# A change to a kernel

A Trainium2 kernel in raw Bass. Each change is traced through the code before it is run; then its result is given, and at the end why.

## The inputs

From the reference program:

~~~python
D_MODEL = 1024
BATCH = 1
SEQ = 512
DEPTH = 2
DEC_BATCH = 1
DEC_SEQ = 32
PAST_LEN = 512
CHUNK = 64
N_RET_HEADS = 4
RET_DK = 128
RET_DV = 256
RET_ROPE_THETA = 10000.0
N_DIFF_HEADS = 8
DIFF_HD = 64
DIFF_ROT = DIFF_HD // 4
ROPE_THETA = 500000.0
Q_BLOCK = 128
D_FF = 2816
CONV_W = 3
EPS = 1e-6
RET_QK = N_RET_HEADS * RET_DK
RET_V = N_RET_HEADS * RET_DV
DIFF_W = N_DIFF_HEADS * 2 * DIFF_HD
SPLITS = (RET_QK, RET_QK, RET_V, RET_V, DIFF_W, DIFF_W, DIFF_W, D_MODEL, D_MODEL)
IN_W = sum(SPLITS)
kernel_name = 'hybrid_retention_diffattn_streaming_step'
_drawn_inputs = setup_inputs
def setup_inputs(seed: int = 0) -> dict:
    key = jax.random.key(seed)
    ks = jax.random.split(key, 24)
    def nrm(k, shape, scale):
        return jax.random.normal(k, shape, jnp.float32) * scale
    return {
        'x_prompt': nrm(ks[0], (BATCH, SEQ, D_MODEL), 1.0),
        'x_sample': nrm(ks[1], (DEC_BATCH, DEC_SEQ, D_MODEL), 1.0),
        'cache_k': nrm(ks[2], (DEPTH, DEC_BATCH, PAST_LEN, N_DIFF_HEADS, 2 * DIFF_HD), 1.0),
        'cache_v': nrm(ks[3], (DEPTH, DEC_BATCH, PAST_LEN, N_DIFF_HEADS, 2 * DIFF_HD), 1.0),
        'state_ret': nrm(ks[4], (DEPTH, DEC_BATCH, N_RET_HEADS, RET_DK, RET_DV), 0.5),
        'state_conv': nrm(ks[5], (DEPTH, DEC_BATCH, CONV_W - 1, 2 * D_FF), 1.0),
        'norm1_g': 1.0 + nrm(ks[6], (DEPTH, D_MODEL), 0.05),
        'w_in': nrm(ks[7], (DEPTH, D_MODEL, IN_W), D_MODEL ** -0.5),
        'ret_norm_g': 1.0 + nrm(ks[8], (DEPTH, RET_DV), 0.05),
        'q_norm_g': 1.0 + nrm(ks[9], (DEPTH, DIFF_HD), 0.05),
        'k_norm_g': 1.0 + nrm(ks[10], (DEPTH, DIFF_HD), 0.05),
        'lambda_q1': nrm(ks[11], (DEPTH, DIFF_HD), 0.1),
        'lambda_k1': nrm(ks[12], (DEPTH, DIFF_HD), 0.1),
        'lambda_q2': nrm(ks[13], (DEPTH, DIFF_HD), 0.1),
        'lambda_k2': nrm(ks[14], (DEPTH, DIFF_HD), 0.1),
        'diff_norm_g': 1.0 + nrm(ks[15], (DEPTH, 2 * DIFF_HD), 0.05),
        'w_branch_a': nrm(ks[16], (DEPTH, RET_V, D_MODEL), RET_V ** -0.5),
        'w_branch_b': nrm(ks[17], (DEPTH, DIFF_W, D_MODEL), DIFF_W ** -0.5),
        'w_out': nrm(ks[18], (DEPTH, D_MODEL, D_MODEL), D_MODEL ** -0.5),
        'norm2_g': 1.0 + nrm(ks[19], (DEPTH, D_MODEL), 0.05),
        'w_up': nrm(ks[20], (DEPTH, D_MODEL, 2 * D_FF), D_MODEL ** -0.5),
        'conv_w': nrm(ks[21], (DEPTH, CONV_W, 2 * D_FF), CONV_W ** -0.5),
        'conv_b': nrm(ks[22], (DEPTH, 2 * D_FF), 0.02),
        'w_down': nrm(ks[23], (DEPTH, D_FF, D_MODEL), D_FF ** -0.5),
    }
def setup_inputs(seed=0):
    import zlib
    import numpy as np
    out = dict(_drawn_inputs(seed))
    spreads = {}
    factors = {'conv_b': 2.787}
    for name, (base, spread) in spreads.items():
        noise = np.random.default_rng([zlib.crc32(name.encode()), seed]).standard_normal(out[name].shape)
        drawn = base * np.exp(spread * noise) if base else spread * noise
        out[name] = __import__('jax').numpy.asarray(drawn.astype(out[name].dtype))
    for name, factor in factors.items():
        out[name] = (out[name] * factor).astype(out[name].dtype)
    return out
~~~

## The kernel

This version passes the check below. Parts that the changes do not touch are left out, as marked.

~~~python
from contextlib import ExitStack
import numpy as np
import concourse.bass as bass
from concourse import mybir
F32 = mybir.dt.float32
F32R = mybir.dt.float32r
ALU = mybir.AluOpType
ACT = mybir.ActivationFunctionType
AX = mybir.AxisListType.X
ds = bass.ds
P = 128
DEPTH = 2
# ... lines 13 to 17 left out
HALF = TOK // 2
NT = SEQ // P
TILES = NT + 1
ROWS = [P] * NT + [DEC]
RET_HEADS, RET_DK, RET_DV = 4, 128, 256
DIFF_HEADS, DIFF_HD, DIFF_ROT = 8, 64, 16
HW = 2 * DIFF_HD
# ... lines 25 to 28 left out
UC = 256
# ... lines 30 to 37 left out
ORDER = [("S", 1), ("D", 4), ("R", 1), ("M", 1), ("F", 1), ("G", 1)]
# ... lines 39 to 67 left out
class Counts:
# ... lines 69 to 79 left out
    def layer(self, sem):
        return sum(self.per.get(name, {}).get(sem, 0) * times for name, times in ORDER)
class Stream:
# ... lines 83 to 111 left out
    def at(self, sem, key=None, k=None):
        if k is None:
            k = self.known.keys[(self.phase, sem, key)] if self.known else 1
        k = max(k, self.waited.get(sem, k))
        self.waited[sem] = k
        if self.known is None:
            return self.handles(sem), 1
        c = self.known
        if self.phase == "P":
            return self.handles(sem), k
        value = c.per.get("P", {}).get(sem, 0) + k
        if self.phase == "end":
            return self.handles(sem), value + DEPTH * c.layer(sem)
        value += c.start(self.phase).get(sem, 0)
        if c.layer(sem):
            value = self.layer * c.layer(sem) + value
        each = c.per.get(self.phase, {}).get(sem, 0)
        if self.index is not None and each:
            value = self.index * each + value
        return self.handles(sem), value
    def own(self):
        sem, k = self.last or (self.step, self.here.get(self.step, 0))
        return self.at(sem, k=k)
    def up(self, sem, key=None, n=1):
        self.here[sem] = self.here.get(sem, 0) + n
        if key is not None and self.first():
            assert (self.phase, sem, key) not in self.seen.keys, (self.phase, sem, key)
            self.seen.keys[(self.phase, sem, key)] = self.here[sem]
        if n == 1:
            self.last = (sem, self.here[sem])
        return self.handles(sem), n
    def note(self, sem, key):
        if self.first():
            self.seen.keys[(self.phase, sem, key)] = self.here[sem]
    def prime(self, sem, n):
        self.e.sem_inc(self.handles(sem), n)
        self.here[sem] = self.here.get(sem, 0) + n
def program(nc, A, known):
# ... lines 150 to 152 left out
    with ctx:
        def sem(name):
# ... lines 155 to 178 left out
        at = 0
# ... lines 180 to 192 left out
        par = sb("par", [P, DEPTH, NVEC + 12 * FT + 2 * DIFF_HD])
# ... lines 194 to 202 left out
        ss = sb("ss", [P, 60])
        ms = sb("ms", [P, 60])
# ... lines 205 to 213 left out
        rawq = sb("rawq", [P, TILES, UC], F32, base)
        rk = rawq
        with ExitStack() as s:
# ... lines 217 to 230 left out
            sums = sb("sums", [P, 2, 2], F32, s)
# ... lines 232 to 250 left out
            up = sb("up", [P, 2, 2, GP + 2], F32, s)
# ... lines 252 to 257 left out
        BANK = dict(mm0=0, mm1=512, s0=1024, s0b=1536, s1=2048, s1b=2560, t=3072, o=3584)
        UP_BANKS = (("s0", "s1", "s0b", "s1b"), ("mm0", "mm1", "t", "o"))
        M_BANKS = ("mm0", "mm1", "t", "o")
        D_BANKS = dict(k=("mm0", "mm1", "o", "mm0", "t"), v=("mm1", "mm0", "mm1", "mm0", "o"))
        TILE_ORDER = (NT,) + tuple(range(NT))
        S_BANKS = ("o", "s0", "s1", "s0b", "s1b")
        def down_bank(n):
            return ("mm0", "mm1", "t")[(n + 2) % 3]
        def pv(bank, rows, n, off=0):
            return ps[0:rows, BANK[bank] + off:BANK[bank] + off + n]
        UNITS = dict(S=1, D=4, R=11, M=16, F=FB + KC, G=FB + KC)
        FIRST = dict(S=0, D=1, R=17, M=28, F=44, G=55)
        LEN = dict(S=[UNIT], D=[UNIT] * 4, R=[UNIT] * 11, M=[UNIT] * 16, F=[UNIT] * FB + [DU] * KC, G=[UNIT] * FB + [DU] * KC)
        def units(phase, l, i):
            def wide(k):
                return UNIT, A["w_units"][ds(l, 1), ds(k, 1), :, :].rearrange("a b p n -> p (a b n)")
            if phase == "D":
# ... lines 275 to 282 left out
        def slot(phase, j):
            return (j + (phase in ("D", "R", "G"))) % 2
# ... lines 285 to 293 left out
        def kv_store(S, e, l, i, name, buf):
            dst = A[f"new_{name}_prompt"][ds(l, 1), 0, :, ds(i * 2, 2), :].rearrange("a (c p) h d -> p (a c) h d", p=P)
            e.dma_start(dst, buf[:, 0:NT, :].rearrange("p c (h d) -> p c h d", h=2)).then_inc(*S.up("kv_out", (name, 0), n=16))
            dst = A[f"new_{name}_sample"][ds(l, 1), 0, :, ds(i * 2, 2), :].rearrange("a s h d -> s a h d")
            e.dma_start(dst, buf[0:DEC, NT:TILES, :].rearrange("p c (h d) -> p c h d", h=2)).then_inc(
                *S.up("kv_out", (name, 4), n=16))
        def sync_program(S):
            e = S.e
            def load_unit(phase, j, what):
                e.wait_ge(*S.at("w_ready", k=2 * j - 4))
                if phase == "D" and j == 1:
                    e.wait_ge(*S.at("mm_ready", k=-NT if S.index else 0))
                if phase == "D" and j > 1:
# ... lines 307 to 322 left out
            e.dma_start(prob[:, :, 0:4 * DIFF_HD], A["lambdas"]).then_inc(*S.up("lambdas", "in", n=16))
            for l in S.layers():
                for phase, _ in ORDER:
                    for i in S.bodies(phase):
# ... lines 327 to 332 left out
                        if phase == "D":
# ... lines 334 to 372 left out
            e.wait_ge(*S.at("st_out0", k=0))
            e.wait_ge(*S.at("st_out1", k=0))
            e.wait_ge(*S.at("cs_out", k=0))
            e.wait_ge(*S.at("w_ready", k=0))
        def pool_program(S):
            e = S.e
            def lo(phase, j, parts=(0, 1)):
                n = prep_len(phase, j)
                s = slot(phase, j)
                for part in parts:
                    a, b = part * n // 2, (part + 1) * n // 2
# ... lines 384 to 391 stand in the diff
                e.wait_ge(*S.at(f"dve_free_{bank}", "mean"))
                e.tensor_tensor(rs1[:, :], ms5[:, :], mhalf[:, 0:TILES], ALU.pow).then_inc(*S.up("rs_ready", "rstd"))
            S.prime("w_ready", 4)
            S.prime("pool_step", 1)
            e.memset(mhalf[:, :], -0.5).then_inc(*S.up("pool_step"))
            e.memset(one[:, :], 1.0).then_inc(*S.up("pool_step", "one"))
            lo("P", 0)
# ... lines 399 to 405 stand in the diff
                    e.memset(rawk[:, NT, :], 0.0).then_inc(*S.up("pool_step"))
                    e.memset(odif[:, NT, :], 0.0).then_inc(*S.up("pool_step"))
                    e.memset(nmax[:, :, :], 0.0).then_inc(*S.up("pool_step"))
# ... lines 409 to 418 stand in the diff
                for _ in S.bodies("R"):
                    for j in range(1, UNITS["R"] + 1):
                        lo("R", j)
                        if j % 3 == 2:
                            h = j // 3
                            e.wait_ge(*S.at("dve_step", ("ms", "ret", h)))
                            e.tensor_tensor(rsr[:, :], msr[:, :], mhalf[:, 0:TILES], ALU.pow).then_inc(*S.up("pool_step", ("rstd", "ret", h)))
                for _ in S.bodies("M"):
                    lo("M", 1)
                    lo("M", 2)
                    power(20, "dif0", 0)
                    power(20, "dif1", 20)
                    for j in range(3, 17):
                        lo("M", j)
                for _ in S.bodies("F"):
                    lo("F", 1)
                    norm_power("t")
                    for j in range(2, UNITS["F"] + 1):
                        lo("F", j)
                for _ in S.bodies("G"):
                    for j in range(1, UNITS["G"] + 1):
                        lo("G", j)
        def pe_program(S):
# ... lines 442 to 469 left out
            def t_tile(j, col, half, X, act=0, dve=0, bank=None, chunk=None, last=None, first=False):
# ... lines 471 to 474 left out
                for c in range(KC):
                    w0 = c * UC + col * P
                    hi, lo = (X[:, c, v, half * HALF:(half + 1) * HALF] for v in (0, 1))
# ... lines 478 to 483 left out
                    e.matmul(out, wh, lo, start=False, stop=False)
# ... lines 485 to 487 left out
            def stats(bank):
                acquire(bank, dve=2)
                e.wait_ge(*S.at("acc_ready", k=0))
                blocks = [(m, m * P, (m + 1) * P) for m in range(NT)] + [(NT, SEQ - DEC, TOK), (NT, SEQ, TOK)]
                for m, a, b in blocks:
                    ins = e.matmul(pv(bank, b - a, 1, m), acc[:, a:b], one[:, :], start=True, stop=True)
                ins.then_inc(*S.up("st_ready", "stats"))
# ... lines 495 to 511 left out
            def n_tile(j, m, X, act=0, dve=0, chunk=None, bank=None):
                bank = bank or mm_bank()
                acquire(bank, act, dve)
                if m < NT:
                    out = pv(bank, P, UC)
                    for c in range(KC):
                        hi, lo = (X[:, c, v, m * P:(m + 1) * P] for v in (0, 1))
# ... lines 519 to 525 left out
                        ins = e.matmul(out, lo, wh, start=False, stop=(c == KC - 1))
# ... lines 527 to 551 left out
            for _ in S.layers():
                for _ in S.bodies("S"):
                    start()
                    for c in range(KC):
                        weights(0, c)
                        for m in range(NT):
                            if m in (0, 2):
                                half_ready(c, m // 2)
                            out = pv(S_BANKS[m], P, UC)
                            hi, lo = (hl1[:, c, v, m * P:(m + 1) * P] for v in (0, 1))
                            wh, wl = (w[:, 0, c * UC:(c + 1) * UC] for w in (whi, wlo))
                            e.matmul(out, hi, wh, start=(c == 0), stop=False)
                            e.matmul(out, hi, wl, start=False, stop=False)
# ... lines 565 to 573 stand in the diff
                    n_unit(0, hl1, banks=D_BANKS["k"])
                    def cached_keys(hh):
                        e.wait_ge(*S.at(f"cache_k{hh}", "in"))
                        acquire("t", act=1)
                        for c in range(NT):
# ... lines 579 to 585 stand in the diff
                                feature_transposes(lambda m: rawq[0:ROWS[m], m, hh * P:(hh + 1) * P], f"s{hh}", ("q", hh), 1, 0)
                    n_unit(1, hl1, after=queries, banks=D_BANKS["v"])
                    cached_keys(0)
                    filled = [0, None]
                    def fill(n):
                        for kind, t, c in FILL[filled[0]:filled[0] + n]:
                            u = 2 if kind == "g" else 3
                            if kind == "s":
                                raw_here(u)
                            elif t == 0:
                                weights(u, c)
                            if c == 0 or kind == "s":
                                filled[1] = mm_bank()
                                acquire(filled[1], act=1, dve=int(kind == "s"))
                            bank, s = filled[1], slot("D", u)
                            if kind == "g":
                                out = pv(bank, P, HALF)
                                w0 = c * UC + (t // 2) * P
                                hi, lo = (hl1[:, c, v, (t % 2) * HALF:(t % 2 + 1) * HALF] for v in (0, 1))
                                wh, wl = whi[:, s, w0:w0 + P], wlo[:, s, w0:w0 + P]
                                e.matmul(out, wh, hi, start=(c == 0), stop=False)
                                e.matmul(out, wh, lo, start=False, stop=False)
                                ins = e.matmul(out, wl, hi, start=False, stop=(c == KC - 1))
                                keys = [("T", 2, t // 2, t % 2)] + ([("end", 2)] if t == 3 else [])
                            elif kind == "q":
                                out = pv(bank, P, UC)
                                hi, lo = (hl1[:, c, v, t * P:(t + 1) * P] for v in (0, 1))
# ... lines 613 to 615 left out
                                ins = e.matmul(out, lo, wh, start=False, stop=(c == KC - 1))
# ... lines 617 to 629 left out
                    def scores(n):
                        hh, ib = steps[n]
                        bank = f"s{n % 2}"
                        if ib < NT:
# ... lines 634 to 640 left out
                            for c in range(2):
                                rows = slice(c * DIFF_HD, (c + 1) * DIFF_HD)
# ... lines 643 to 764 left out
                for _ in S.bodies("M"):
# ... lines 766 to 779 left out
                    def ret_ready(c, half):
                        if c == 0:
                            e.wait_ge(*S.at("dve_free_s1", ("lo", "ret", KC - 3)))
                        if c == KC - 2:
                            e.wait_ge(*S.at("dve_free_s0", ("lo", "ret", KC - 2)))
                        if c == KC - 1:
                            e.wait_ge(*S.at("dve_free_s1", ("lo", "ret", KC - 1)))
# ... lines 787 to 793 left out
                    def dif_ready(c, half):
                        if c == 0:
                            e.wait_ge(*S.at("dve_free_s1", ("lo", "dif", KC - 3)))
                        if c == KC - 2:
                            e.wait_ge(*S.at("dve_free_s0", ("lo", "dif", KC - 2)))
                        if c == KC - 1:
                            e.wait_ge(*S.at("dve_free_s1", ("lo", "dif", KC - 1)))
                    for u in range(4):
                        t_unit(8 + u, hl1, dve=1, chunk=dif_ready if u == 0 else None)
                    def merged(c, half):
                        if c == 0:
                            e.wait_ge(*S.at("dve_step", ("lo", "mer", 10, 3)))
                        if c >= KC - 2:
                            e.wait_ge(*S.at("dve_step", ("lo", "mer", 11, 2 * (c - KC + 2) + half)))
                    for u in range(4):
                        t_unit(12 + u, hl2, dve=1, chunk=merged if u == 0 else None)
                def feed_forward(phase):
                    start()
                    for j in range(FB):
                        for t in range(4):
                            t_tile(j, 1 - t // 2, t % 2, hl1, dve=1 + t % 2, bank=UP_BANKS[j % 2][t], last=(t == 3), first=(t == 0),
                                   chunk=half_ready if phase == "F" and j == 0 and t < 2 else None)
                            if phase == "F" and j == 0 and t == 0:
                                stats("t")
                            if phase == "F" and j == 0 and t == 2:
                                spread("mm0", "mm1")
# ... lines 820 to 825 left out
                    def down(u, half, k0, k1):
                        n = 2 * u + half
                        s = slot(phase, FB + u)
                        a, width = half * HALF, HALF + 2 * half
                        out = pv(down_bank(n), P, width)
                        if k0 == 0:
                            acquire(down_bank(n), dve=1 + half)
                        for k in range(k0, k1):
# ... lines 834 to 836 left out
                            hi, lo = (act[:, k, v, a:a + width] for v in (0, 1))
                            e.matmul(out, wh, hi, start=(k == 0), stop=False)
                            e.matmul(out, wh, lo, start=False, stop=False)
# ... lines 840 to 872 left out
        def act_program(S):
# ... lines 874 to 935 left out
            for l in S.layers():
                for _ in S.bodies("S"):
# ... lines 938 to 940 left out
                    for m in range(NT):
                        e.wait_ge(*S.at("mm_ready", ("N", 0, m)))
                        e.activation(rawq[:, m, :], pv(S_BANKS[m], P, UC), ACT.Copy, scale=rs1[:, m:m + 1]).then_inc(
# ... lines 944 to 947 left out
                for p in S.bodies("D"):
                    def square(buf, name):
                        e.wait_ge(*S.own())
                        e.activation(prob[:, :, :].rearrange("p a b -> p (a b)")[:, 0:TILES * UC],
                                     buf[:, :, :].rearrange("p a b -> p (a b)"), ACT.Square).then_inc(
                                         *S.up("act_step", key=("sq", name)))
                    for s in ("dve_step", "dve_free_o", "kv_out", "o_ready", "t_ready", "dve_free_mm1", "dve_free_s1b",
                              "act_free_mm0", "act_free_mm1", "act_free_t", "act_free_o", "act_free_s0", "act_free_s1"):
                        e.wait_ge(*S.at(s, k=0))
                    square(rawq, "q")
                    prev = None
# ... lines 959 to 965 stand in the diff
                        for m in TILE_ORDER:
                            bank = D_BANKS[name][m]
                            if m == 0 and u == 0:
                                hi("D", 1, 0)
                                hi("D", 1, 1)
                            if m < NT:
                                e.wait_ge(*S.at("mm_ready", ("N", u, m)))
                                e.activation(buf[:, m, :], pv(bank, P, UC), ACT.Copy, scale=rs1[:, m:m + 1]).then_inc(
                                    *S.up(f"act_free_{bank}", (name, m)))
# ... lines 975 to 981 stand in the diff
                                    e.activation(qdT[:, hh, :], pv(f"s{hh}", P, TOK), ACT.Copy,
                                                 scale=DIFF_HD ** -0.5).then_inc(*S.up(f"act_free_s{hh}", ("q", hh)))
                                for c in range(2):
                                    rows = slice(c * DIFF_HD, (c + 1) * DIFF_HD)
                                    e.wait_ge(*S.own())
                                    e.activation(qs[rows, :, c * DEC:(c + 1) * DEC], qdT[rows, :, SEQ:TOK], ACT.Copy).then_inc(
                                        *S.up("act_step", key=("qs", c)))
                    e.wait_ge(*S.at("t_ready", ("kc", 0)))
                    e.activation(kcT[:, :], pv("t", P, PAST), ACT.Copy).then_inc(*S.up("act_free_t", ("kc", 0)))
                    cache_load(S, e, l, p, 1, "k")
                    def take_filled(n):
                        for kind, tt in filled_at(n):
                            if (kind, tt) == ("g", 1):
                                hi("D", 3, 0)
                                hi("D", 3, 1)
                            if kind == "g":
# ... lines 998 to 1002 left out
                                if tt == 3:
                                    hi("D", 4, 0)
                                    hi("D", 4, 1)
                            elif kind == "q":
# ... lines 1007 to 1010 left out
                                e.activation(rawq[:, tt, :], pv(bank, P, UC), ACT.Copy, scale=rs1[:, tt:tt + 1]).then_inc(
                                    *S.up(f"act_free_{bank}", ("q'", tt)))
                            else:
                                rest_copy("mm1", ("N", 3, NT), prev)
                    steps = [(hh, ib) for hh in range(2) for ib in range(TILES)]
                    def exps(n):
# ... lines 1017 to 1022 left out
                        if ib < NT:
                            k = (ib + 1) * P
                            for c in range(2):
                                src = pv(f"s{b}", P, k, c * 512)
                                dst = prob[:, b, c * 512:c * 512 + k]
                                i = e.activation(dst, src, ACT.Exp, bias=nmax[:, b, c:c + 1], accum_out=sums[:, b, c:c + 1])
# ... lines 1029 to 1032 left out
                        else:
                            e.activation(prob[0:2 * DEC, b, 0:TOK], pv(f"s{b}", 2 * DEC, TOK), ACT.Exp,
                                            bias=nmax[0:2 * DEC, b, 0:1], accum_out=sums[0:2 * DEC, b, 0:1]).then_inc(
# ... lines 1036 to 1086 left out
                for _ in S.bodies("R"):
# ... lines 1088 to 1098 left out
                    for hh in range(RET_HEADS):
                        for u, buf in ((0, rk), (1, vr), (2, gs)):
                            if hh == 0 and u == 0:
                                continue
                            for m in TILE_ORDER:
# ... lines 1104 to 1118 left out
                                if m < NT:
# ... lines 1120 to 1124 left out
                                    else:
                                        e.activation(buf[:, m, :], pv(bank, P, UC), ACT.Copy, scale=rs1[:, m:m + 1]).then_inc(
# ... lines 1127 to 1315 left out
                            norm_square(c, part)
                for _ in S.bodies("F"):
                    feed_forward("F")
                for _ in S.bodies("G"):
                    feed_forward("G")
        def squares(S, e, hh, ib):
            r = ROWS[ib]
            bank = "to"[ib % 2]
            key = ("o", hh, ib) if ib < NT else ("os", hh)
            e.wait_ge(*S.at(f"dve_free_{bank}", key))
            e.wait_ge(*S.own())
            e.activation(acc[0:r, 0:RET_DV], pv(bank, r, RET_DV), ACT.Square, accum_out=ssr[0:r, ib, hh:hh + 1]).then_inc(
# ... lines 1328 to 1337 stand in the diff
                e.tensor_scalar(ms5[:, 0:NT], pv(bank, P, NT), 1.0 / D_MODEL, EPS, ALU.mult, ALU.add).then_inc(
                    *S.up(f"dve_free_{bank}"))
                e.tensor_scalar(ms5[0:2 * DEC, NT:TILES], pv(bank, 2 * DEC, 1, NT), 1.0 / D_MODEL, EPS, ALU.mult, ALU.add).then_inc(
                    *S.up(f"dve_free_{bank}", "mean"))
            def spread_copy(bank, scale):
                e.wait_ge(*S.at("s_ready", "spread"))
                e.wait_ge(*S.own())
                e.tensor_scalar(spread_rstd[:, :], pv(bank, P, TOK), scale, None, ALU.mult).then_inc(
                    *S.up(f"dve_free_{bank}", "spread"))
            def norm_lo(c, part, g):
                h = span(part)
                e.wait_ge(*S.at("h_hi", ("hi", c, part)))
                e.wait_ge(*S.own())
                e.scalar_tensor_tensor(out=hl1[:, c, 1, h], in0=x[:, c, h], scalar=g, in1=hl1[:, c, 0, h].bitcast(F32),
                                       op0=ALU.mult, op1=ALU.subtract).then_inc(*S.up("h_lo", ("lo", c, part)))
            def norm_sum(c, part):
                e.wait_ge(*S.at("sq_ready", ("sq", c, part)))
                e.wait_ge(*S.own())
                e.tensor_tensor(acc[:, :], acc[:, :], sq[:, c % 2, :], ALU.add).then_inc(*S.up("acc_ready", ("acc", c)))
            def normed_samples():
                e.wait_ge(*S.own())
                e.tensor_tensor(xs[:, :, :], hl1[:, :, 0, SEQ:TOK].bitcast(F32), hl1[:, :, 1, SEQ:TOK].bitcast(F32), ALU.add).then_inc(
                    *S.up("xs_ready", "xs"))
            def norm_behind(n, g, sums):
                if n == 2 * KC - 1:
                    norm_lo(KC - 1, 1, g(KC - 1))
                    if sums:
                        norm_sum(KC - 1, 1)
                elif n >= 2 and n % 2 == 0:
                    norm_lo(n // 2 - 1, None, g(n // 2 - 1))
                    if n > 2 and sums:
# ... lines 1369 to 1374 left out
            e.memset(ss[:, :], 1.0).then_inc(*S.up("dve_step"))
# ... lines 1376 to 1385 left out
            for l in range(DEPTH):
                v = prob[:, l, 0:4 * DIFF_HD].rearrange("p (a b) -> p a b", a=4)
                e.wait_ge(*S.own())
                e.tensor_tensor(v[:, 0:2, :], v[:, 0:2, :], v[:, 2:4, :], ALU.mult).then_inc(*S.up("dve_step"))
                e.wait_ge(*S.own())
                e.tensor_reduce(lam_sum[:, 2 * l:2 * l + 2], v[:, 0:2, :], AX, ALU.add).then_inc(*S.up("lam_ready"))
            for l in S.layers():
                def sample_sum(buf, bank, key, *name):
                    e.wait_ge(*S.at(f"act_free_{bank}", ("rest",) + key))
                    for g in (2, 3):
                        e.wait_ge(*S.own())
                        e.scalar_tensor_tensor(out=rest[:, :], in0=ps[g * DEC:(g + 1) * DEC, BANK[bank]:BANK[bank] + UC],
                                               scalar=rs1[0:DEC, NT:TILES], in1=rest[:, :], op0=ALU.mult, op1=ALU.add).then_inc(
                                                   *S.up("dve_step"))
                    e.wait_ge(*S.own())
                    e.scalar_tensor_tensor(out=buf, in0=pv(bank, DEC, UC), scalar=rs1[0:DEC, NT:TILES], in1=rest[:, 0:UC],
                                           op0=ALU.mult, op1=ALU.add).then_inc(*S.up(f"dve_free_{bank}", ("rest",) + name))
                def layer_lambda(l):
                    e.wait_ge(*S.at("tables", k=0))
                    e.wait_ge(*S.at("params", k=0))
                    e.wait_ge(*S.at("act_step", "lexp"))
                    e.wait_ge(*S.own())
                    e.tensor_tensor(lam[:, l:l + 1], lam_exp[:, 2 * l + 1:2 * l + 2], lam_exp[:, 2 * l:2 * l + 1], ALU.subtract).then_inc(
                        *S.up("dve_step"))
                    e.wait_ge(*S.own())
                    e.tensor_tensor(lam[:, l:l + 1], lam[:, l:l + 1], lamc[:, l:l + 1], ALU.subtract).then_inc(*S.up("dve_step"))
                    e.wait_ge(*S.own())
                    e.memset(sgn[0:DEC, l:l + 1], 1.0).then_inc(*S.up("dve_step"))
                    e.wait_ge(*S.own())
                    e.tensor_copy(sgn[DEC:2 * DEC, l:l + 1], lam[0:DEC, l:l + 1]).then_inc(*S.up("dve_step"))
# ... lines 1416 to 1422 stand in the diff
                    e.tensor_scalar(hr[:, :], rs1[:, :], 0.5, None, ALU.mult).then_inc(*S.up("dve_step"))
                    layer_lambda(l)
                for p in S.bodies("D"):
                    lreg = l
                    e.wait_ge(*S.at("pool_step", k=0))
                    def qk_sums(name):
# ... lines 1429 to 1437 stand in the diff
                        e.tensor_tensor(b3, b3, rstd[:, 0:20].unsqueeze(2).broadcast_to([P, 20, DIFF_HD]), ALU.mult).then_inc(
                            *S.up("dve_step"))
# ... lines 1440 to 1445 stand in the diff
                        t1, t2 = (rt[:, k, :].rearrange("p (m h d) -> p m h d", m=TILES, h=4) for k in (0, 1))
                        e.wait_ge(*S.own())
                        e.tensor_tensor(t1, x2, s, ALU.mult).then_inc(*S.up("dve_step"))
                        e.wait_ge(*S.own())
                        e.tensor_tensor(t2, x1, s, ALU.mult).then_inc(*S.up("dve_step"))
                        e.wait_ge(*S.own())
                        e.tensor_tensor(x1, x1, c, ALU.mult).then_inc(*S.up("dve_step"))
                        e.wait_ge(*S.own())
                        e.tensor_tensor(x2, x2, c, ALU.mult).then_inc(*S.up("dve_step"))
                        e.wait_ge(*S.own())
                        e.tensor_tensor(x1, x1, t1, ALU.subtract).then_inc(*S.up("dve_step"))
                        e.wait_ge(*S.own())
# ... lines 1458 to 1465 stand in the diff
                    def maxes(n):
                        hh, ib = steps[n]
                        b = n % 2
                        e.wait_ge(*S.at("s_ready", ("s", n)))
                        if n >= 2:
                            e.wait_ge(*S.at("act_free_s%d" % b, ("exp", n - 2)))
                        if ib < NT:
                            k = (ib + 1) * P
                            v = pv(f"s{b}", P, 1024).rearrange("p (c n) -> p c n", c=2)
                            e.wait_ge(*S.own())
                            e.memset(v[0:CHUNK, :, k - CHUNK:k], NEG).then_inc(*S.up("dve_step"))
                            e.wait_ge(*S.own())
                            e.tensor_reduce(nmax[:, b, :], v[:, :, 0:k], AX, ALU.max, negate=True).then_inc(
                                *S.up("dve_step", key=("max", n)))
                        else:
                            e.wait_ge(*S.own())
                            e.tensor_reduce(nmax[0:2 * DEC, b, 0:1], pv(f"s{b}", 2 * DEC, TOK), AX, ALU.max, negate=True).then_inc(
                                *S.up("dve_step", key=("max", n)))
                    def combine(n):
# ... lines 1485 to 1490 left out
                        if ib < NT:
                            k = (ib + 1) * P
                            e.reciprocal(rinv[:, n % 4, 0:2], sums[:, b, :]).then_inc(*S.up("dve_step"))
                            e.wait_ge(*S.own())
                            e.scalar_tensor_tensor(out=rinv[:, n % 4, 2:3], in0=sums[:, b, 0:1], scalar=lam[:, ds(lreg, 1)], in1=rinv[:, n % 4, 1:2], op0=ALU.mult, op1=ALU.mult).then_inc(
                                *S.up("dve_step"))
                            e.wait_ge(*S.own())
                            e.scalar_tensor_tensor(out=prob[:, b, 0:k], in0=prob[:, b, 512:512 + k], scalar=rinv[:, n % 4, 2:3], in1=prob[:, b, 0:k], op0=ALU.mult, op1=ALU.add).then_inc(
                                *S.up("dve_step", key=("a", n)))
                        else:
                            r = 2 * DEC
                            e.reciprocal(rinv[0:r, n % 4, 0:1], sums[0:r, b, 0:1]).then_inc(*S.up("dve_step"))
# ... lines 1503 to 1510 left out
                    def weights_of_sample(n):
# ... lines 1512 to 1518 left out
                        e.tensor_tensor(aTs[:, 0:NT, :], v[:, 0:NT, 0:DEC], aTt[:, 0:NT, :], ALU.add).then_inc(
                            *S.up("dve_free_t"))
                        e.wait_ge(*S.own())
                        e.tensor_tensor(aTs[0:DEC, NT, :], v[0:DEC, NT, 0:DEC], aTt[0:DEC, NT, :], ALU.add).then_inc(
# ... lines 1523 to 1525 left out
                    for n in range(10):
# ... lines 1527 to 1530 left out
                        if ("s", 0) in filled_at(n - 1):
                            e.wait_ge(*S.at("s_ready", ("q", 1)))
                            sample_sum(rawq[0:DEC, NT, :], "mm1", ("N", 3, 4), "q'")
                for _ in S.bodies("R"):
                    for hh in range(RET_HEADS):
# ... lines 1536 to 1552 left out
                        e.tensor_tensor(t1, x2, s, ALU.mult).then_inc(*S.up("dve_step"))
                        e.wait_ge(*S.own())
                        e.tensor_tensor(t2, x1, s, ALU.mult).then_inc(*S.up("dve_step"))
                        e.wait_ge(*S.own())
                        e.tensor_tensor(x1, x1, c, ALU.mult).then_inc(*S.up("dve_step"))
                        e.wait_ge(*S.own())
                        e.tensor_tensor(x2, x2, c, ALU.mult).then_inc(*S.up("dve_step"))
                        e.wait_ge(*S.own())
                        e.tensor_tensor(x1, x1, t1, ALU.subtract).then_inc(*S.up("dve_step"))
                        e.wait_ge(*S.own())
                        e.tensor_tensor(x2, x2, t2, ALU.add).then_inc(*S.up("dve_step", key=("rope", hh)))
# ... lines 1564 to 1571 left out
                        def gate(m):
# ... lines 1573 to 1575 left out
                            e.scalar_tensor_tensor(out=gs[:, m, :], in0=gs[:, m, :], scalar=1.0,
                                                   in1=pv(bank, P, UC), op0=ALU.add, op1=ALU.mult).then_inc(
# ... lines 1578 to 1598 left out
                        for g in (2, 3):
                            e.wait_ge(*S.own())
                            e.tensor_tensor(rest[:, :], ps[g * DEC:(g + 1) * DEC, BANK[bank]:BANK[bank] + UC], rest[:, :], ALU.add).then_inc(
                                *S.up("dve_step"))
                        e.wait_ge(*S.own())
                        e.tensor_tensor(rest[:, 0:UC], pv(bank, DEC, UC), rest[:, 0:UC], ALU.add).then_inc(
# ... lines 1605 to 1623 left out
                        e.scalar_tensor_tensor(out=gs[0:DEC, NT, :], in0=gs[0:DEC, NT, :], scalar=1.0,
                                               in1=rest[:, 0:UC], op0=ALU.add, op1=ALU.mult).then_inc(
# ... lines 1626 to 1631 left out
                        e.scalar_tensor_tensor(out=sout[:, 1, :], in0=sin[:, :], scalar=g32[:, head:head + 1],
                                               in1=pv("s1", P, RET_DV), op0=ALU.mult, op1=ALU.add).then_inc(
# ... lines 1634 to 1638 left out
                        e.tensor_scalar(msr[:, :], ssr[:, :, head], 1.0 / RET_DV, EPS,
                                        ALU.mult, ALU.add).then_inc(*S.up("dve_step", key=("ms", "ret", hh)))
                        e.wait_ge(*S.at("pool_step", ("rstd", "ret", hh)))
                        e.tensor_tensor(rsr[:, :], rsr[:, :], rs1[:, :], ALU.mult).then_inc(*S.up("dve_step", key=("rsr", hh)))
                for _ in S.bodies("M"):
                    e.wait_ge(*S.at("act_free_o", k=0))
                    e.wait_ge(*S.at("act_free_t", k=0))
                    def sums_of_dif(q):
                        e.wait_ge(*S.at("act_step", ("sqd", q)))
                        e.wait_ge(*S.own())
                        e.tensor_reduce(ss[:, q * 20:q * 20 + 20], squares_of_dif[:, :, :].rearrange("p m (h d) -> p (m h) d", h=4), AX, ALU.add).then_inc(
                            *S.up("dve_step", key=("ssd", q)))
                        mean(20, HW, f"dif{q}", q * 20)
# ... lines 1652 to 1671 left out
                    def ret_lo(c):
# ... lines 1673 to 1675 left out
                        e.scalar_tensor_tensor(out=hl2[:, c, 1, :], in0=pv(f"s{c % 2}", P, TOK), scalar=g, in1=hl2[:, c, 0, :].bitcast(F32),
                                               op0=ALU.mult, op1=ALU.subtract).then_inc(
                                                   *S.up(f"dve_free_s{c % 2}", ("lo", "ret", c)))
# ... lines 1679 to 1703 left out
                    for u in range(4):
                        j = 4 + u
                        for t in range(4):
                            bank = M_BANKS[t]
                            c, h0 = 2 * u + t // 2, (t % 2) * HALF
                            if t % 2:
                                e.wait_ge(*S.at(f"act_free_s{c % 2}", ("dif", c)))
                                e.wait_ge(*S.own())
                                e.scalar_tensor_tensor(out=hl1[:, c, 1, :], in0=pv(f"s{c % 2}", P, TOK), scalar=gd[:, ds(l, 1)],
                                                       in1=hl1[:, c, 0, :].bitcast(F32), op0=ALU.mult, op1=ALU.subtract).then_inc(
                                    *S.up(f"dve_free_s{c % 2}", ("lo", "dif", c)))
# ... lines 1715 to 1718 left out
                            e.scalar_tensor_tensor(out=mer[:, c, h0:h0 + HALF], in0=mer[:, c, h0:h0 + HALF], scalar=1.0,
                                                   in1=pv(bank, P, HALF), op0=ALU.add, op1=ALU.mult).then_inc(
# ... lines 1721 to 1723 left out
                    for u in range(4):
                        j = 8 + u
                        for t in range(4):
# ... lines 1727 to 1731 left out
                            e.scalar_tensor_tensor(out=tb[:, c, h0:h0 + HALF], in0=tb[:, c, h0:h0 + HALF], scalar=1.0,
                                                   in1=pv(bank, P, HALF), op0=ALU.add, op1=ALU.mult).then_inc(
                                *S.up(f"dve_free_{bank}"))
                            e.wait_ge(*S.own())
                            e.scalar_tensor_tensor(out=mer[:, c, h0:h0 + HALF], in0=mer[:, c, h0:h0 + HALF], scalar=0.5,
                                                   in1=tb[:, c, h0:h0 + HALF], op0=ALU.mult, op1=ALU.add).then_inc(
# ... lines 1738 to 1740 left out
                            e.scalar_tensor_tensor(out=hl2[:, c, 1, h0:h0 + HALF], in0=mer[:, c, h0:h0 + HALF], scalar=0.5, in1=hl2[:, c, 0, h0:h0 + HALF].bitcast(F32), op0=ALU.mult, op1=ALU.subtract).then_inc(
                                *S.up("dve_step", key=("lo", "mer", j, t)))
                    for n in range(2 * KC):
# ... lines 1744 to 1747 left out
                        e.tensor_tensor(v, v, pv(M_BANKS[t], P, HALF), ALU.add).then_inc(*S.up(f"dve_free_{M_BANKS[t]}", ("x", u, t)))
                        norm_behind(n, lambda c: column(l, NORM2 + c), True)
                def feed_forward(phase):
# ... lines 1751 to 1766 left out
                    def taps(j, s):
                        e.wait_ge(*S.at("act_step", ("tap0", j, s)))
                        for v in (1, 2):
                            e.wait_ge(*S.own())
                            e.scalar_tensor_tensor(out=ca[:, s, :], in0=up[:, j % 2, s, v:v + GP], scalar=w(2 + v, j, s), in1=ca[:, s, :],
                                                   op0=ALU.mult, op1=ALU.add).then_inc(
                                *S.up("dve_step", key=("taps", j, s) if v == 2 else None))
                    def gated(j):
                        e.wait_ge(*S.at("act_step", ("th", j)))
                        e.wait_ge(*S.own())
                        e.scalar_tensor_tensor(out=th[:, :], in0=th[:, :], scalar=1.0, in1=ca[:, 1, :],
                                               op0=ALU.add, op1=ALU.mult).then_inc(*S.up("dve_step"))
# ... lines 1779 to 1795 left out
                    if phase == "F":
                        norm_mean("t")
# ... lines 1798 to 1815 left out
                    for n in range(2 * KC):
# ... lines 1817 to 1819 left out
                        if n % 2 == 0:
                            v = x[:, c, 0:HALF]
                            e.tensor_tensor(v, v, pv(bank, P, HALF), ALU.add).then_inc(*S.up(f"dve_free_{bank}", ("x", n)))
                        else:
                            v = x[:, c, HALF:SEQ]
                            e.tensor_tensor(v, v, pv(bank, P, SEQ - HALF), ALU.add).then_inc(*S.up(f"dve_free_{bank}"))
                            v = x[:, c, SEQ:TOK]
                            e.tensor_tensor(v, v, pv(bank, P, DEC, SEQ + 2 - HALF), ALU.add).then_inc(*S.up(f"dve_free_{bank}", ("x", n)))
# ... lines 1828 to 1845 left out
        with nc.Block() as block:
            @block.sync
            def _(e):
                sync_program(Stream(e, "sync", known, seen, sem))
            @block.gpsimd
            def _(e):
                pool_program(Stream(e, "pool", known, seen, sem))
            @block.tensor
            def _(e):
                pe_program(Stream(e, "pe", known, seen, sem))
            @block.scalar
            def _(e):
                act_program(Stream(e, "act", known, seen, sem))
            @block.vector
            def _(e):
                dve_program(Stream(e, "dve", known, seen, sem))
# ... lines 1862 to 1926 left out
~~~

## The check

Each version is built for the chip and then run in the instruction-level simulator with its race detector on. The run must end, and the outputs must be finite and agree with the reference within bounds. A version can fail by a data race, a semaphore race, a deadlock, NaN or inf, wrong values, a read of memory that it has not written, or a refusal by the build. The simulator fills memory that was never written with NaN and refuses most reads of bytes that still belong to an earlier tile.

## Change 1, to the kernel above

~~~diff
--- before.py
+++ after.py
@@ -384,8 +384,8 @@
                     e.wait_ge(*S.at("hi_ready", ("hi", j, part) if phase == "P" else None, None if phase == "P" else 2 * j - 1 + part))
                     e.tensor_tensor(wlo[:, s, a:b], raw[:, s, a:b], whi[:, s, a:b].bitcast(F32), ALU.subtract).then_inc(
                         *S.up("w_ready", ("lo", j, part)))
-            def power(n, key, at=0):
-                e.wait_ge(*S.at("dve_step", ("ms", key)))
+            def power(n, key, at=0, sem="dve_step"):
+                e.wait_ge(*S.at(sem, ("ms", key)))
                 e.tensor_tensor(rstd[:, at:at + n], ms[:, at:at + n], mhalf[:, at:at + n], ALU.pow).then_inc(
                     *S.up("pool_step", ("rstd", key)))
             def norm_power(bank):
@@ -399,7 +399,7 @@
             for l in S.layers():
                 for _ in S.bodies("S"):
                     lo("S", 1)
-                    norm_power("t")
+                    norm_power("mm1")
                     for s in ("act_step", "dve_step", "cs_out"):
                         e.wait_ge(*S.at(s, k=0))
                     e.memset(rawq[:, NT, :], 0.0).then_inc(*S.up("pool_step", "zeroed"))
@@ -409,10 +409,14 @@
                     e.wait_ge(*S.own())
                     e.memset(qs[:, :, :], 0.0).then_inc(*S.up("pool_step"))
                 for p in S.bodies("D"):
-                    power(20, "q")
-                    lo("D", 1)
+                    if p == 0:
+                        lo("D", 1)
+                        power(20, "q", sem="qk_sum")
+                    else:
+                        power(20, "q", sem="qk_sum")
+                        lo("D", 1)
                     lo("D", 2, (0,))
-                    power(20, "k")
+                    power(20, "k", sem="qk_sum")
                     lo("D", 2, (1,))
                     lo("D", 3)
                     lo("D", 4)
@@ -565,9 +569,9 @@
                             ins = e.matmul(out, lo, wh, start=False, stop=(c == KC - 1))
                             if c == KC - 1:
                                 ready(ins, ("N", 0, m))
-                    stats("t")
                     e.wait_ge(*S.at("xs_ready", k=0))
                     ready(sample_products(S_BANKS[NT], 0), ("N", 0, NT), ("end", 0))
+                    stats("mm1")
                 for p in S.bodies("D"):
                     start()
                     tile[0] = 1
@@ -579,7 +583,7 @@
                             ins = e.transpose(pv("t", P, P, c * P), kc_n[:, c, :], ident)
                         ins.then_inc(*S.up("t_ready", ("kc", hh)))
                     def queries(m):
-                        if m == 1:
+                        if m == (2 if p == 0 else 1):
                             e.wait_ge(*S.at("tables", k=0))
                             e.wait_ge(*S.at("dve_step", ("rope", "q")))
                             for hh in range(2):
@@ -959,7 +963,7 @@
                     for u, (name, buf) in enumerate((("k", rawk), ("v", vd))):
                         if u == 1:
                             e.wait_ge(*S.at("dve_free_t", ("rest", "k")))
-                            e.wait_ge(*S.at("dve_step", ("ss", "q")))
+                            e.wait_ge(*S.at("qk_sum", ("ss", "q")))
                             square(rawk, "k")
                             hi("D", 2, 0)
                             hi("D", 2, 1)
@@ -975,7 +979,7 @@
                             else:
                                 rest_copy(bank, ("N", u, m), prev)
                                 prev = (f"dve_free_{bank}", ("rest", name))
-                            if u == 1 and m == 2:
+                            if u == 1 and m == (3 if p == 0 else 2):
                                 e.wait_ge(*S.at("pool_step", k=0))
                                 for hh in range(2):
                                     e.wait_ge(*S.at("s_ready", ("q", hh)))
@@ -1328,10 +1332,10 @@
                 *S.up(f"act_free_{bank}", key))
         def dve_program(S):
             e = S.e
-            def mean(n, width, key, at=0, sums=None):
+            def mean(n, width, key, at=0, sums=None, sem="dve_step"):
                 e.wait_ge(*S.own())
                 e.tensor_scalar(ms[:, at:at + n], ss[:, at:at + n] if sums is None else sums, 1.0 / width, EPS, ALU.mult, ALU.add).then_inc(
-                    *S.up("dve_step", key=("ms", key)))
+                    *S.up(sem, key=("ms", key)))
             def norm_mean(bank):
                 e.wait_ge(*S.at("st_ready", "stats"))
                 e.wait_ge(*S.own())
@@ -1416,7 +1420,7 @@
                     e.wait_ge(*S.own())
                     e.tensor_tensor(gd[:, l:l + 1], vecs[:, l, 18:19], lamc[:, 2 + l:3 + l], ALU.mult).then_inc(*S.up("dve_step"))
                 for _ in S.bodies("S"):
-                    norm_mean("t")
+                    norm_mean("mm1")
                     e.wait_ge(*S.at("pool_step", "zeroed"))
                     sample_sum(rawq[0:DEC, NT, :], S_BANKS[NT], ("N", 0, NT), "q")
                     e.wait_ge(*S.at("rs_ready", "rstd"))
@@ -1429,9 +1433,9 @@
                         e.wait_ge(*S.at("act_step", ("sq", name)))
                         e.wait_ge(*S.own())
                         e.tensor_reduce(ss[:, 0:20], prob[:, :, :].rearrange("p a b -> p (a b)")[:, 0:TILES * UC].rearrange(
-                            "p (g d) -> p g d", d=DIFF_HD), AX, ALU.add).then_inc(*S.up("dve_step", key=("ss", name)))
-                        mean(20, DIFF_HD, name)
-                    def qk_apply(buf, name, v):
+                            "p (g d) -> p g d", d=DIFF_HD), AX, ALU.add).then_inc(*S.up("qk_sum", key=("ss", name)))
+                        mean(20, DIFF_HD, name, sem="qk_sum")
+                    def qk_apply(buf, name, v, between=None):
                         e.wait_ge(*S.at("pool_step", ("rstd", name)))
                         b3 = buf[:, :, :].rearrange("p m (h d) -> p (m h) d", d=DIFF_HD)
                         e.wait_ge(*S.own())
@@ -1440,6 +1444,8 @@
                         e.wait_ge(*S.own())
                         e.tensor_tensor(b3, b3, qkg[:, ds(lreg, 1), v, :].broadcast_to([P, 20, DIFF_HD]), ALU.mult).then_inc(
                             *S.up("dve_step"))
+                        if between:
+                            between()
                         b4 = buf[:, :, :].rearrange("p m (h d) -> p m h d", d=DIFF_HD)
                         x1, x2 = b4[:, :, :, 0:8], b4[:, :, :, 8:16]
                         c, s = (t.unsqueeze(2).broadcast_to([P, TILES, 4, 8]) for t in (dcos, dsin))
@@ -1458,8 +1464,11 @@
                         e.tensor_tensor(x2, x2, t2, ALU.add).then_inc(*S.up("dve_step", key=("rope", name)))
                     qk_sums("q")
                     sample_sum(rawk[0:DEC, NT, :], "t", ("N", 0, 4), "k")
-                    qk_apply(rawq, "q", 0)
-                    qk_sums("k")
+                    if p == 0:
+                        qk_apply(rawq, "q", 0, between=lambda: qk_sums("k"))
+                    else:
+                        qk_apply(rawq, "q", 0)
+                        qk_sums("k")
                     qk_apply(rawk, "k", 1)
                     sample_sum(vd[0:DEC, NT, :], "o", ("N", 1, 4), "v")
                     steps = [(hh, ib) for hh in range(2) for ib in range(TILES)]
~~~

### Trace

1. The hunks, in order.
   - `power` gains a `sem` parameter. It reads `ms` and `mhalf` and writes `rstd`.
   - The Pool S body's `norm_power("t")` becomes `"mm1"`.
   - The Pool D body runs `lo("D", 1)` before `power(20, "q")` when `p == 0`, and both powers wait on `qk_sum`.
   - PE S moves `stats` behind the sample products, from bank t to mm1.
   - PE D calls `queries` at m == 2 when `p == 0`.
   - ACT waits on `qk_sum` for `("ss","q")`, and its `qdT`/`qs` copies move to m == 3 when `p == 0`.
   - `mean` gains `sem`.
   - DVE S uses `norm_mean("mm1")`.
   - `qk_sums` raises `qk_sum`, and `qk_apply` gains `between`.
   - DVE D puts `qk_sums("k")` between q's scaling and its rotation when `p == 0`.

2. New name: `qk_sum`. `handles` is the function `sem(name)`, whose body is left out, and no printed line lists permitted names. The incrementers are `tensor_reduce` and `mean`, both on DVE. The waiters are ACT, Pool and DVE's own `S.own()`. Each body counts ss q = 1, ms q = 2, ss k = 3, ms k = 4, so a later body expects `index * 4 + k`. Eight bodies make 32. One engine increments it, so no foreign increment can meet a wait.

3. Do bodies with different orders break the recorded keys? `up` records a key only under `first()`, so p = 1..3 reuse the counts of p = 0.
   - On `qk_sum` the order is ss q, ms q, ss k, ms k in both branches.
   - On `dve_step` the D body now has sample k, q's two scalings, q's rotation, then k's steps, in both branches. Left on `dve_step`, ss k and ms k would have moved `("rope","q")`. The new semaphore removes that.
   - On `pool_step` rstd q precedes rstd k. On `w_ready` the order is D1, D2 part 0, D2 part 1, D3, D4 in both branches.
   - ACT's `("q", hh)` goes to `act_free_s0` and `act_free_s1`, whereas the v tiles raise `act_free_mm0` and `act_free_mm1`. Moving from m == 2 to m == 3 exchanges nothing within one semaphore.

4. Is `p` a Python value? The printed `k=-NT if S.index else 0` already branches on the body index at build time. `("D", 4)` gives four bodies, and the engines test the same `p`.

5. Stats in S. PE writes mm1 through `acquire(bank, dve=2)` and raises `st_ready`. DVE `norm_mean("mm1")` waits for `st_ready` and raises `dve_free_mm1` twice, the second with key `"mean"`. Pool `norm_power("mm1")` waits for exactly that key. The two frees match `dve=2`. F keeps all three calls on t, and its keys carry phase F.

6. Can mm1 be overwritten while DVE reads it? In D, unit 0 runs m = 4, 0, 1, 2, 3 on t, mm0, mm1, o, mm0, so mm1 is third. ACT begins D with `dve_free_mm1` at `k=0`, which now includes the two S reads. PE goes through `acquire`, whose body is left out; the explicit `act=`/`dve=` counts are its bookkeeping, and the two frees are declared there. S's own banks are o, s0, s1, s0b and s1b, so mm1 clashes with none of them.

7. Does stats coming last deadlock S? Sample products wait on `xs_ready` at `k=0`, an earlier phase's total. Stats wait on `acc_ready` at `k=0`, also earlier. Neither needs `rs1`. DVE waits for `st_ready`, Pool for the mean, and the `rs1` consumers for `rs_ready`. The chain runs one way.

8. Could something have relied on S's last `mm_ready` implying that stats had read `acc`? Pool reaches the rawq memset only after `norm_power("mm1")`, hence after stats. ACT's rawq copies take `scale=rs1`, which Pool's `norm_power` writes; the wait in lines 938 to 940 is left out. The printed `acc` overwrite by ACT is in `squares`, used far later. DVE reaches D only after `norm_mean`, which needs `st_ready`.

9. D, p = 0, `ss` and `ms`. DVE reduces q into `ss`, and `mean` reads it after `S.own()` = (`qk_sum`, 1). Then ms q reaches 2, and Pool writes `rstd` and raises `("rstd","q")`. `qk_apply` waits for that before scaling, so `ms` has been read before `qk_sums("k")` overwrites it.

10. Is `rstd` replaced too early? Pool's second power waits for ms k (4). That mean follows the multiply by `rstd[:, 0:20]`, the gain multiply, and the k reduction, each behind `S.own()`. The lambda is called after both multiplies, so q's use of `rstd` is complete.

11. `prob` as square scratch: ACT's `square(rawk, "k")` waits for `("ss","q")` on `qk_sum`, raised by the reduce that read q's squares. The k reduce waits for `("sq","k")`. `rawk` row NT comes from `sample_sum` on t, and ACT waits `dve_free_t ("rest","k")` before squaring. DVE scales `rawk` only after its sums, so ACT has finished reading it.

12. Rotation after `between`: `t1` starts with `S.own()`, which is now (`qk_sum`, 4). That orders it behind the mean and the earlier gain multiply. The Trainium skill's Vector engine page says back-to-back instructions do not make a read-after-write safe without a semaphore; this wait supplies one. The k rotation reuses `rt` only after q's rotation on the same chain.

13. Deadlock in p = 0.
   - Pool sits in `lo("D", 1)` until `hi_ready` counts 1 and 2. ACT issues these at u == 0, m == 0, after square q and the t rest copy, needing only PE tile NT and the D1 load. `load_unit` for D1 waits for `w_ready` -2 and `mm_ready` 0, both earlier.
   - Pool then does power q. DVE scales q and waits for sq k.
   - ACT issues square k after the unit 0 tiles, `("rest","k")` and ss q, with no need of q's rotation.
   - DVE finishes k's mean and rotates q.

14. PE unit 1 goes through tiles NT, 0, 1, 2 and then waits for `("rope","q")`. ACT frees mm1 and mm0 through tiles NT, 0, 1, 2 meanwhile. Placed at m == 2, ACT would wait for `s_ready` after copying tile 2, which PE has issued; at m == 3 it copies tile 3, issued after the transposes. m == 3 is the last of TILE_ORDER, so the `qdT` and `qs` writes still happen.

15. ACT's `pool_step` wait there is `k=0`, a past total. Pool's power k needs hi D2 part 0 for `lo("D", 2, (0,))`; ACT issues that straight after square k, before any `s_ready` wait. For p = 1..3 the old order remains under the renamed semaphore.

16. Weighing: no printed line yields a fault. The riskiest access is `mean`'s overwrite of `ms` and Pool's second write of `rstd` inside q's `qk_apply`. It is closed by the wait on `("rstd","q")` together with Pool's wait on `("ms","k")`. The remaining exposure is the unseen `acquire` and `sem` bodies. The forecast is that the version should pass.

Verdict before the run: it passes the check (chance of passing: 87 in 100).

### Result

The version passed the check. It also gave the right result on a Trainium2 chip.

## Why change 1 passed

A near version failed with a data race:

~~~text
RaceCondition: Single-core race (core 0)
WRITE(ms) without proper synchronization with prior op READ(ms) which is Pool instruction #32, but this WRITE is only synchronized with Pool instructions through #28.
Prior Instruction I-757 :  PL TensorTensor wait:S[dve_step]>=96 out=[dt.float32@rstd_set:[[60, 128], [1, 20]]] in=[dt.float32@ms_set:[[60, 128], [1, 20]], dt.float32@mhalf_set:[[60, 128], [1, 20]]] op=AluOpType.pow  update:S[pool_step]++1
[cut]
~~~

From that version to this one (the hunks that bear on the fault; one other is left out):

~~~diff
--- before.py
+++ after.py
@@ -385,6 +385,6 @@
                     e.tensor_tensor(wlo[:, s, a:b], raw[:, s, a:b], whi[:, s, a:b].bitcast(F32), ALU.subtract).then_inc(
                         *S.up("w_ready", ("lo", j, part)))
-            def power(n, key, at=0):
-                e.wait_ge(*S.at("dve_step", ("ms", key)))
+            def power(n, key, at=0, sem="dve_step"):
+                e.wait_ge(*S.at(sem, ("ms", key)))
                 e.tensor_tensor(rstd[:, at:at + n], ms[:, at:at + n], mhalf[:, at:at + n], ALU.pow).then_inc(
                     *S.up("pool_step", ("rstd", key)))
@@ -412,10 +412,10 @@
                     if p == 0:
                         lo("D", 1)
-                        power(20, "q")
+                        power(20, "q", sem="qk_sum")
                     else:
-                        power(20, "q")
+                        power(20, "q", sem="qk_sum")
                         lo("D", 1)
                     lo("D", 2, (0,))
-                    power(20, "k")
+                    power(20, "k", sem="qk_sum")
                     lo("D", 2, (1,))
                     lo("D", 3)
@@ -1333,8 +1333,8 @@
         def dve_program(S):
             e = S.e
-            def mean(n, width, key, at=0, sums=None):
+            def mean(n, width, key, at=0, sums=None, sem="dve_step"):
                 e.wait_ge(*S.own())
                 e.tensor_scalar(ms[:, at:at + n], ss[:, at:at + n] if sums is None else sums, 1.0 / width, EPS, ALU.mult, ALU.add).then_inc(
-                    *S.up("dve_step", key=("ms", key)))
+                    *S.up(sem, key=("ms", key)))
             def norm_mean(bank):
                 e.wait_ge(*S.at("st_ready", "stats"))
@@ -1434,6 +1434,6 @@
                         e.wait_ge(*S.own())
                         e.tensor_reduce(ss[:, 0:20], prob[:, :, :].rearrange("p a b -> p (a b)")[:, 0:TILES * UC].rearrange(
-                            "p (g d) -> p g d", d=DIFF_HD), AX, ALU.add).then_inc(*S.up("dve_step", key=("ss", name)))
-                        mean(20, DIFF_HD, name)
+                            "p (g d) -> p g d", d=DIFF_HD), AX, ALU.add).then_inc(*S.up("qk_sum", key=("ss", name)))
+                        mean(20, DIFF_HD, name, sem="qk_sum")
                     def qk_apply(buf, name, v, between=None):
                         e.wait_ge(*S.at("pool_step", ("rstd", name)))
~~~

Its easiest breaking point is that `p == 0` issues `qk_sums("k")` before q's rotation, while later bodies issue it after. The rule is in the code: `up` records a key's count only under `self.first()`, and `at` adds `index * each`, so every body must reach each key at the same count.

On `dve_step` it does not. In body 0 of the near version, q's sum and mean give 2, `sample_sum` 4, the two scalings 6, k's sum 7 and `("ms", "k")` 8. Later bodies run the six rotation operations first, so k's mean is increment 14. Pool, waiting for 8, is released at the rotation's second multiply, six increments early.

That `power` reads `ms` before k's mean is written, and nothing orders that mean's write after the read: the message's WRITE(ms) against I-757's READ(ms). The message names neither body nor key; its numbers do. Pool #28 and #32 are four apart, as `power(20, "q")` and `power(20, "k")` are in a body with `p` above 0, with three `lo` subtractions between them; in body 0 they are two apart. So I-757 is `power(20, "k")` in a later body.

`*S.up("qk_sum", key=("ss", name))` and `mean(20, DIFF_HD, name, sem="qk_sum")` fix the counts at 1, 2, 3, 4 in both branches. With these increments off `dve_step`, that semaphore reaches `("rope", "q")` at the same count in both branches. The kernel before the change used one order throughout, so `dve_step` was safe there.

The trace in hindsight. The forecast was right. Step 3 decided it: it asked whether bodies with different orders break the recorded keys and closed that with `qk_sum`. It named the moved `("rope", "q")`; the key behind the near version's race is `("ms", "k")`, recorded at 8 where later bodies reach it at 14. Step 16 rates `ms` the riskiest access, but argues from the order inside one body.

Steps 2, 6 and 14 leaned on unprinted bodies (`sem`, `acquire`, `n_unit`), and step 4 inferred that `p` is known at build time. The build and simulator pass settle that the name is accepted and the branch on `p` works there; the chip's right result is separate evidence.

To carry over. When one pass of a repeated body issues its steps in a different order and wait values are recorded from the first pass, recount every key on each shared semaphore for both orders; a key that moves needs a wait value that covers its step in both orders, for example its own count for each order or, as here, a semaphore whose own order stays the same.
